# A change to a kernel

A Trainium2 kernel in raw Bass. Each change is traced through the code before it is run; then its result is given, and at the end why.

## The inputs

From the reference program:

~~~python
D_MODEL = 1024
BATCH = 1
SEQ = 256
DEPTH = 2
DEC_BATCH = 1
DEC_SEQ = 1024
PAST_LEN = 128
HEAD_DIM = 64
D_MIX = D_MODEL
D_DIL = 3 * D_MIX // 8
D_NA = D_MIX // 4
D_CONV = D_MIX - D_DIL - D_NA
N_DIL_HEADS = D_DIL // HEAD_DIM
N_NA_HEADS = D_NA // HEAD_DIM
D_IN = 3 * D_MIX
CONV_WIDTH = 3
DIL_BRANCHES = ((128, 1), (512, 4), (2048, 16))
DIL_BLOCK = 128
GRID_W = 64
NA_ROWS = 8
NA_COLS = 16
NA_COL_BLOCK = 16
NA_KEY_COLS = 32
ROPE_THETA = 10000.0
D_FF = -(-8 * D_MODEL // (3 * 256)) * 256
RMS_EPS = 1e-6
kernel_name = 'hybrid_bidir_conv_dilated_natten_encoder'
_drawn_inputs = setup_inputs
def setup_inputs(seed: int = 0) -> dict:
    key = jax.random.key(seed)
    ks = jax.random.split(key, 14)
    nrm = lambda k, shape, scale: jax.random.normal(k, shape, jnp.float32) * scale
    gain = lambda k: 1.0 + 0.05 * jax.random.normal(k, (DEPTH, D_MODEL), jnp.float32)
    return {
        'x_prompt': nrm(ks[0], (BATCH, SEQ, D_MODEL), 1.0),
        'x_sample': nrm(ks[1], (DEC_BATCH, DEC_SEQ, D_MODEL), 1.0),
        'g_pre_mix': gain(ks[2]),
        'w_in': nrm(ks[3], (DEPTH, D_MODEL, D_IN), D_MODEL ** -0.5),
        'conv_w': nrm(ks[4], (DEPTH, CONV_WIDTH, D_CONV), CONV_WIDTH ** -0.5),
        'rpb': nrm(ks[5], (DEPTH, N_NA_HEADS, 2 * NA_ROWS - 1, 2 * NA_COLS - 1), 0.2),
        'w_out': nrm(ks[6], (DEPTH, D_MIX, D_MODEL), D_MIX ** -0.5),
        'g_post_mix': gain(ks[7]),
        'g_pre_ffn': gain(ks[8]),
        'w_gate': nrm(ks[9], (DEPTH, D_MODEL, D_FF), D_MODEL ** -0.5),
        'w_up': nrm(ks[10], (DEPTH, D_MODEL, D_FF), D_MODEL ** -0.5),
        'w_down': nrm(ks[11], (DEPTH, D_FF, D_MODEL), D_FF ** -0.5),
        'g_post_ffn': gain(ks[12]),
    }
def setup_inputs(seed=0):
    import zlib
    import numpy as np
    out = dict(_drawn_inputs(seed))
    spreads = {}
    factors = {}
    for name, (base, spread) in spreads.items():
        noise = np.random.default_rng([zlib.crc32(name.encode()), seed]).standard_normal(out[name].shape)
        drawn = base * np.exp(spread * noise) if base else spread * noise
        out[name] = __import__('jax').numpy.asarray(drawn.astype(out[name].dtype))
    for name, factor in factors.items():
        out[name] = (out[name] * factor).astype(out[name].dtype)
    return out
~~~

## The kernel

This version passes the check below. Parts that the changes do not touch are left out, as marked.

~~~python
from contextlib import ExitStack
import numpy as np
import concourse.bass as bass
from concourse import mybir
F32 = mybir.dt.float32
F32R = mybir.dt.float32r
ALU = mybir.AluOpType
ACT = mybir.ActivationFunctionType
P = 128
DEPTH = 2
D = 1024
KT = D // P
S_SAMPLE, S_PROMPT = 1024, 256
T = S_SAMPLE + S_PROMPT
CHUNKS = ((0, 512), (512, 512), (1024, 256))
NCH = len(CHUNKS)
TILES = T // P
HD = 64
# ... lines 19 to 21 left out
FT = D_FF // P
GRID_W, NA_ROWS, NA_COLS = 64, 8, 16
EPS = 1e-6
SCRATCH = 256
# ... lines 26 to 33 stand in the diff
    if i < 2:
        return 0, 4
    if i >= 6:
        return 4, 4
    return i - 2, 5
NA_UNITS = [(i, h) + na_keys(i) for i in range(TILES) for h in range(2)]
NU = len(DIL_UNITS)
NP = NU // 2
BLOCKS = 5
DIL = (0, 1, 2)
# ... lines 44 to 50 stand in the diff
SUM_BANK = 7
WARM = 20
CONV_AT = (1, 513, S_SAMPLE + 2)
STAGES = FT // 2
# ... lines 55 to 60 stand in the diff
    starts = [0]
    for u in units:
        starts.append(starts[-1] + len(quads(u[3])))
    return starts
class Numbered(dict):
    def __init__(self, keys):
        super().__init__()
        for key in keys:
            assert key not in self, key
# ... lines 70 to 102 left out
for L in range(DEPTH):
# ... lines 104 to 126 left out
LOADED, BEFORE, holder, count = {}, {}, {}, {}
for unit in WEIGHTS:
    s = SLOT[unit]
    count[s] = count.get(s, 0) + 1
# ... lines 131 to 135 left out
def gate_up(L, s, c=None):
# ... lines 137 to 142 left out
def last_stage(L):
    first = first_block(L + 1) if L + 1 < DEPTH else []
# ... lines 145 to 149 left out
    for L in range(DEPTH):
# ... lines 151 to 163 left out
DN_AT = {g: n for n, g in enumerate(DN)}
# ... lines 165 to 173 left out
    for L in range(DEPTH):
# ... lines 175 to 186 left out
for L in range(DEPTH):
# ... lines 188 to 195 left out
def earlier(event):
    same = [ev for ev in EVENTS if ev[1] == event[1]]
    at = same.index(event)
# ... lines 199 to 212 left out
    for L in range(DEPTH):
# ... lines 214 to 225 left out
ON_VECTOR = [(-1, "x", 0), (-1, "x", 1)] + [(2 * L + 1, "x", 0) for L in range(DEPTH - 1)]
# ... lines 227 to 229 left out
Z_LAST = [(2 * DEPTH - 1, "x", c, k) for c in range(NCH) for k in range(KT)]
Z_HALF = Numbered(Z_STEPS + Z_LAST)
Z = Numbered(Z_STEPS + Z_LAST)
XHI = Numbered([q for q in SQUARE if q[1] == "x"])
XLO = Numbered([q for q in SQUARE if q[1] == "x"])
# ... lines 235 to 240 stand in the diff
    inv = (f(1.0) / (f(10000.0) ** (np.arange(0, HD, 2, dtype=f) / f(HD)))).astype(f)
    ang = (np.arange(S_SAMPLE, dtype=f)[None, :] * inv[:, None]).astype(f)
    cos, sin = np.cos(ang).astype(f), np.sin(ang).astype(f)
# ... lines 244 to 252 stand in the diff
    cmask = np.tile(np.where(ok, 0.0, MASKED).astype(f), (2, 1))
    eye_ones = np.concatenate([np.eye(P, dtype=f), np.ones((P, P), f)], 1)
    return np.ascontiguousarray(np.concatenate([cos128, sin128, log, cmask], 1)), eye_ones
def build(nc, xt, w_in, w_out, w_gate, w_up, w_down, gains, conv_w, rpb, tables, small, mixed,
          parked, out):
    with ExitStack() as ctx:
        at = [SCRATCH]
        def place(name, shape, dt=F32, offset=None):
            size = int(np.prod(shape[1:])) * 4
            if offset is None:
                offset, at[0] = at[0], at[0] + (size + 31) // 32 * 32
            assert offset + size <= TOP, (name, offset + size)
            return nc.alloc_sbuf_tensor_at(name, shape, dt, offset=offset)
        XH = [place(f"XH{c}", [P, KT, n], F32R) for c, (t0, n) in enumerate(CHUNKS)]
        x_at = at[0]
        XL = [place(f"XL{c}", [P, KT, n], F32R) for c, (t0, n) in enumerate(CHUNKS)]
        X = [place(f"X{c}", [P, KT, n], offset=x_at + KT * t0 * 4) for c, (t0, n) in enumerate(CHUNKS)]
        RS = place("RS", [P, T])
        w_at = at[0]
        at[0] += 5 * 8192
        EYE = place("EYE", [P, 2 * P])
        ident, ones = EYE[:, 0:P], EYE[:, P:2 * P]
# ... lines 275 to 279 left out
        base = at[0]
        slots = [w_at + 8192 * s for s in range(5)] + \
                [base + o for o in (91168, 57376, 65568, 73760, 82976)]
        WH = [place(f"WH{s}", [P, KT, P], F32R, offset=o) for s, o in enumerate(slots)]
        WL = [place(f"WL{s}", [P, KT, P], F32R, offset=o + 4096) for s, o in enumerate(slots)]
        RAW = [place(f"RAW{s}", [P, KT, P], offset=o + 4096) for s, o in enumerate(slots)]
        QH = place("QH", [P, T], F32R, offset=base)
        QL = place("QL", [P, T], F32R, offset=base + 5120)
        KH = place("KH", [P, T], F32R, offset=base + 10240)
        KL = place("KL", [P, T], F32R, offset=base + 15360)
# ... lines 290 to 311 stand in the diff
        SQ = {k: place(f"SQ{k}", [P, 2, 512], offset=base + o) for k, o in (("y", 40992), ("x", 45088))}
        SS2 = place("SS2", [P, 256], offset=base + 81952)
        SS = {k: place(f"SS{k}", [P, 512], offset=base + o) for k, o in (("y", 49184), ("x", 51232))}
        RT = [place(f"RT{i}", [P, 512], offset=base + 53280 + 2048 * i) for i in range(2)]
        HH = [place(f"HH{t}", [P, T], F32R, offset=base + 57376 + 5120 * t) for t in range(2)]
        HL = [place(f"HL{t}", [P, T], F32R, offset=base + 67616 + 5120 * t) for t in range(2)]
        HF = [place(f"HF{t}", [P, T], offset=base + 67616 + 5120 * t) for t in range(2)]
        SG = place("SG", [P, T], offset=base + 77856)
        PS = ctx.enter_context(nc.psum_tensor("PS", [P, 8, 512], F32))
        def sem(name):
            return ctx.enter_context(nc.semaphore(name))
# ... lines 323 to 331 left out
        s_tab = sem("tab")
        s_log = sem("log")
        s_bias_in = sem("bias_in")
# ... lines 335 to 347 left out
        s_stack_lo = sem("stack_lo")
        s_vt = sem("vt")
        s_vh = sem("vh")
# ... lines 351 to 356 stand in the diff
        s_ptl = sem("ptl")
        s_pv = sem("pv")
        s_recip = sem("recip")
# ... lines 360 to 362 left out
        s_yb = sem("yb")
# ... lines 364 to 379 left out
        s_add = sem("add")
# ... lines 381 to 383 left out
        s_half = sem("half")
# ... lines 385 to 406 left out
            key = (e, kind, c, k)
            return (s_addv, ADD_V[key]) if key[:3] in ON_VECTOR else (s_add, ADD[key])
        def conv_out(c):
# ... lines 410 to 415 stand in the diff
            views = {"k": w_in, "q": w_in, "v": w_in, "c": w_in, "h": w_in, "b": w_in, "o": w_out,
                     "g": w_gate, "u": w_up, "d": w_down}
            def column(kind, i):
                if kind in "kqv":
                    part = "qkv".index(kind)
                    return part * 3 + i if i in DIL else 9 + part * 2 + i - 3
# ... lines 422 to 424 left out
            def load(unit):
                L, kind, i = unit
                s = SLOT[unit]
                if BEFORE[unit] is not None:
                    sp.wait_ge(s_group, final(BEFORE[unit]))
                sp.dma_start(RAW[s][:, :, :].rearrange("p t n -> p (t n)"),
                             views[kind][L, column(kind, i), :, :]).then_inc(s_load[s], 16)
            def chunk_of(flat, c):
                t0, n = CHUNKS[c]
# ... lines 434 to 440 stand in the diff
                sp.wait_ge(s_drained, DRAIN[key])
                if SWAP[key] > 1:
                    sp.wait_ge(s_rope, SWAP[key] - 1)
                SWAP.step(key)
                for q in range(4):
                    o = q ^ 1
                    sp.dma_start(SW[32 * o:32 * o + 32, 0:n], RAW_OF[part][32 * q:32 * q + 32, span(c)]) \
                        .then_inc(s_swap, 16)
            def residual(e, c):
                L = e // 2
                sp.wait_ge(s_group, GROUP[(L, "u", FT - 1, c) if e % 2 else (L, "o", KT - 1, c)])
                if e:
                    sp.wait_ge(s_zst[c], 16 * e)
                src = chunk_of(xt if e == 0 else parked[(e - 1) % 2], c)
                sp.dma_start(X[c][:, :, :].rearrange("p t n -> p (t n)"), src).then_inc(s_res[c], 16)
            def store(e, c):
                sp.wait_ge(s_z, Z[e, "x", c, KT - 1])
# ... lines 458 to 460 left out
            def store_last(e, c):
                n = CHUNKS[c][1]
                for k in range(0, KT, 2):
                    sp.wait_ge(s_z, Z[e, "x", c, k + 1])
                    sp.dma_start(chunk_of(out, c)[:, k * n:(k + 2) * n],
                                 stream(e)[c][:, k:k + 2, :].rearrange("p t n -> p (t n)")) \
                        .then_inc(s_zst[c], 16)
            def taps(L, j):
                if L + j:
                    sp.wait_ge(s_tap, 3 * (3 * L + j))
                sp.dma_start(CW, conv_w[L, j, :, :]).then_inc(s_cw, 16)
# ... lines 472 to 478 stand in the diff
                    rows = slice(1, 15) if half == 0 else slice(0, 14)
                    for h in range(2):
                        sp.dma_start(EB[64 * half:64 * half + 64, h, :, :], rpb[L, 2 * j + h, :, rows, :]) \
                            .then_inc(s_bias_in, 16)
            load((0, "k", 0))
            sp.dma_start(G[:, :], gains).then_inc(s_gains, 16)
            for i in range(4):
                sp.dma_start(ACC[0][:, 2 * i:2 * i + 2, :].rearrange("p t n -> p (t n)"),
# ... lines 487 to 492 left out
            sp.dma_start(EYE[:, :], small).then_inc(s_small, 16)
# ... lines 494 to 496 left out
            for L in range(DEPTH):
# ... lines 498 to 537 left out
                sp.wait_ge(s_stack_lo, STACK_LO[L, "q", 4, 2])
                load((L, "o", 4))
                sp.wait_ge(s_yout, 16 * 4 * (L + 1))
                sp.wait_ge(s_cout, 32 * 2 * (L + 1))
                for c, (t0, n) in enumerate(CHUNKS):
                    sp.wait_ge(s_drained, DRAIN[L, "b", 2, c])
# ... lines 544 to 550 left out
                sp.wait_ge(s_masked, NU * (BLOCKS * L + 5))
                load((L, "o", 7))
                sp.wait_ge(s_pv, NP * (BLOCKS * L + 5))
                load((L, "g", 0))
                sp.wait_ge(s_yb, 2 * TILES * (BLOCKS * L + 5))
# ... lines 556 to 576 left out
                if L + 1 < DEPTH:
# ... lines 578 to 582 left out
                    sp.wait_ge(s_h, HID[L, FT - 1, 2])
# ... lines 584 to 593 left out
            for c in range(NCH):
                sp.wait_ge(s_zst[c], 16 * (2 * DEPTH + (KT // 2 - 1 if c == 2 else 0)))
        @block.gpsimd
        def _(pool):
            def low(unit):
# ... lines 599 to 602 left out
            def add(e, kind, c, k):
# ... lines 604 to 626 left out
            def scale_taps(L, j):
                pool.wait_ge(s_tap, 3 * (3 * L + j + 1))
                for c in range(NCH):
                    own = TA[:, CONV_AT[c] - 1:CONV_AT[c] - 1 + CHUNKS[c][1]]
                    nc.gpsimd.tensor_tensor(own, own, RS[:, span(c)], ALU.mult) \
                        .then_inc(s_scaled_y, SCALED_Y.step((L, j, c)))
            def mixed_low(L, c, m):
                b0, b1 = MIXED_PIECES[m]
                pool.wait_ge(s_mhi, MIXED[L, c, m])
                src = YB[:, span(c)] if b0 == LAST else conv_out(c) if b1 == KT else X[c][:, b0:b1, :]
# ... lines 637 to 639 left out
                nc.gpsimd.tensor_tensor(dst, src, high_part.bitcast(F32), ALU.subtract).then_inc(s_mlo, 1)
# ... lines 641 to 755 left out
        def _(act):
            def high(unit):
# ... lines 758 to 761 left out
            def square(src, e, kind, c, k):
# ... lines 763 to 774 left out
                nc.scalar.activation(dst, src, ACT.Square).then_inc(s_sq, SQUARE.step((e, kind, c, k)))
# ... lines 776 to 798 left out
            def split(L, part, b, c):
                key = (L, part, b, c)
                if b in DIL:
# ... lines 802 to 804 left out
                if part == "k" and c == 0:
                    if b:
                        act.wait_ge(s_scored, NU * (BLOCKS * L + b))
                    else:
                        act.wait_ge(s_xl, XLO[2 * L - 1, "x", 2, KT - 1])
                        for cc in range(NCH) if L else ():
                            act.wait_ge(s_zst[cc], 16 * 2 * L)
# ... lines 812 to 822 stand in the diff
                first = NU * nb
                def exp(u):
                    i, h, k0, nkt = units[u]
                    act.wait_ge(s_masked, first + u + 1)
                    nc.scalar.activation(PR[:, u % 2, 0:nkt * P], PR[:, u % 2, 0:nkt * P], ACT.Exp,
                                         scale=-1.0, bias=NM[:, u % 4:u % 4 + 1],
                                         accum_out=SM[:, u % 4:u % 4 + 1]).then_inc(s_exped, 1)
                def across(pair):
# ... lines 831 to 838 stand in the diff
                    for g, (a, n) in enumerate(quads(units[u][3])):
                        act.wait_ge(s_tp, tp + starts[u] + g + 1)
                        nc.scalar.activation(
                            PT[u % 2][:, 0, a:a + n, :].rearrange("p t q -> p (t q)"),
                            PS[:, 4 + g, 0:n * P], ACT.Copy).then_inc(s_pth, 1)
                    if u + 1 < NU:
                        exp(u + 1)
                    beside(u)
                across(NP - 1)
            def store_block(L, b):
                act.wait_ge(s_yb, 2 * TILES * (BLOCKS * L + b + 1))
                act.dma_start(mixed[b, :, :], YB[:, :]).then_inc(s_yout, 16)
# ... lines 851 to 854 left out
            def mixed_high(L, c, m):
                b0, b1 = MIXED_PIECES[m]
                if b0 == LAST:
                    act.wait_ge(s_yb, 2 * (TILES * (BLOCKS * L + LAST) + min(4 * c + 4, TILES)))
                    src, dst = YB[:, span(c)], XH[c][:, b0, :]
                elif b1 == KT:
                    act.wait_ge(s_drained, DRAIN[L, "b", 2, c])
                    src, dst = conv_out(c), XH[c][:, b0, :]
                else:
                    act.wait_ge(s_mload[c], 32 * (L + 1))
                    src, dst = X[c][:, b0:b1, :], XH[c][:, b0:b1, :]
                nc.scalar.activation(dst, src, ACT.Copy).then_inc(s_mhi, MIXED.step((L, c, m)))
            def out_drain(L, c, i):
                e, n = 2 * L, CHUNKS[c][1]
                ps = PS[:, OUT_BANK(c, i), 0:n]
                act.wait_ge(s_group, GROUP[L, "o", i, c])
                square(ps, e, "y", c, i)
                nc.scalar.activation(YO[c][:, i, :], ps, ACT.Copy).then_inc(s_yo, YO_DONE.step((L, "o", i, c)))
# ... lines 873 to 1087 left out
        def _(dve):
            def add_square(e, kind, c, k):
# ... lines 1090 to 1093 left out
                nc.vector.tensor_tensor(SS[kind][:, 0:n], SS[kind][:, 0:n], SQ[kind][:, k % 2, 0:n],
                                        ALU.add).then_inc(s_addv, ADD_V.step((e, kind, c, k)))
            def step(e, c, k):
# ... lines 1097 to 1102 left out
                if k < KT:
# ... lines 1104 to 1107 left out
                    nc.vector.tensor_tensor(z, z, X[c][:, k, :], ALU.add).then_inc(s_z, Z.step(key))
# ... lines 1109 to 1121 left out
            def drain(L, part, i, c):
# ... lines 1123 to 1136 left out
                ps = PS[:, bank_of(*key), 0:CHUNKS[c][1]]
# ... lines 1138 to 1146 left out
                else:
                    own = TA[:, CONV_AT[c] - 1:CONV_AT[c] - 1 + CHUNKS[c][1]]
                    ins = nc.vector.tensor_tensor(conv_out(c), ps, own, ALU.mult)
                ins.then_inc(s_drained, DRAIN.step(key))
            def rope(L, part, b, c):
                key = (L, part, b, c)
                n = CHUNKS[c][1]
                raw = RAW_OF[part][:, span(c)]
# ... lines 1155 to 1163 left out
                nc.vector.tensor_tensor(raw, raw, SW[:, 0:n], ALU.add).then_inc(s_rope, ROPE.step(key))
            def low(L, part, b, c):
# ... lines 1166 to 1168 left out
                nc.vector.tensor_tensor(dst[:, span(c)], RAW_OF[part][:, span(c)],
                                        high_part[:, span(c)].bitcast(F32), ALU.subtract) \
                    .then_inc(s_stack_lo, STACK_LO.step(key))
            def tap(L, j, n):
                if n == 0:
                    dve.wait_ge(s_cw, 16 * (3 * L + j + 1))
                    dve.wait_ge(s_drained, DRAIN[L, "h", j, 2])
                    nc.vector.tensor_scalar(TA[:, 0:T + 1], TC[:, 1:T + 2], CW[:, 1:2], None, ALU.mult) \
                        .then_inc(s_tap, 1)
                    return
                at = (None, 0, 2)[n]
# ... lines 1180 to 1190 stand in the diff
                units, starts, tp = units_of(b), quad_starts(units_of(b)), TP_BASE[nb]
                first = NU * nb
                def mask(u):
                    i, h, k0, nkt = units[u]
                    if u == 0 and b not in DIL:
                        dve.wait_ge(s_biased, 5 * (2 * L + b - 2))
                    dve.wait_ge(s_scored, first + u + 1)
# ... lines 1198 to 1206 stand in the diff
                    nc.vector.tensor_tensor(YS[0:HD, :, :], ps[:, :, 1, :], YS[0:HD, :, :], ALU.add) \
                        .then_inc(s_summed, 1)
                    dve.wait_ge(s_summed, 2 * (NP * nb + pair) + 1)
                    nc.vector.tensor_tensor(YS[0:HD, :, :], ps[:, :, 0, :], YS[0:HD, :, :], ALU.add) \
                        .then_inc(s_summed, 1)
                def y(pair):
                    i = units[2 * pair][0]
                    if pair == 0 and b:
                        dve.wait_ge(s_yout, 16 * (4 * L + b))
                    dve.wait_ge(s_summed, 2 * (NP * nb + pair + 1))
# ... lines 1217 to 1227 stand in the diff
                    for g, (a, n) in enumerate(quads(units[u][3])):
                        dve.wait_ge(s_pth, tp + starts[u] + g + 1)
                        high = PT[u % 2][:, 0, a:a + n, :].rearrange("p t q -> p (t q)")
                        nc.vector.tensor_tensor(
                            PT[u % 2][:, 1, a:a + n, :].rearrange("p t q -> p (t q)"),
                            PS[:, 4 + g, 0:n * P], high.bitcast(F32), ALU.subtract) \
# ... lines 1234 to 1238 left out
                    if u % 2:
                        a = u % 4 - 1
                        dve.wait_ge(s_exped, first + u + 1)
                        nc.vector.reciprocal(RC[:, :, :], SM[:, a:a + 2].unsqueeze(2).to_broadcast([P, 2, HD])) \
                            .then_inc(s_recip, 1)
                    beside(u)
# ... lines 1245 to 1252 stand in the diff
                t = i if i < 8 else i - 8
                e = 6 + 2 * (na_keys(i)[0] % 8 - t)
                return EB[:, h, e:e + 2 * nkt, :].rearrange("p r k -> p (r k)")
            def masked_biases(L, j):
                dve.wait_ge(s_bias_in, 16 * (9 * L + 4 * (j + 1) + 1))
                e3 = EB[:, :, :, :].rearrange("p h r k -> p (h r) k")
                nc.vector.tensor_tensor(e3, e3, CMASK[:, :].unsqueeze(1).to_broadcast([P, 28, GRID_W]),
                                        ALU.add).then_inc(s_biased, 1)
            def inner_biases(L, j):
# ... lines 1262 to 1265 left out
                nc.vector.memset(IB[0:64, :, 8:10, :], MASKED).then_inc(s_biased, 1)
                nc.vector.memset(IB[64:128, :, 0:1, :], MASKED).then_inc(s_biased, 1)
                nc.vector.memset(IB[64:128, :, 9:10, :], MASKED).then_inc(s_biased, 1)
# ... lines 1269 to 1281 left out
            def accumulate(L, s, c, k):
# ... lines 1283 to 1286 left out
                ps = PS[:, bank_of(*key), 0:CHUNKS[c][1]]
# ... lines 1288 to 1304 left out
            for L in range(DEPTH):
                for c in range(NCH):
                    for part in "qv" if L and c == 0 else "kqv":
                        drain(L, part, 0, c)
                    if c < 2:
                        rope(L, "k", 0, c)
                        if c:
                            low(L, "k", 0, 0)
                            low(L, "q", 0, 0)
                        rope(L, "q", 0, c)
                low(L, "k", 0, 1)
                low(L, "q", 0, 1)
                for b in range(BLOCKS):
                    nb = BLOCKS * L + b
                    steps = fill_steps(L, b)
                    cover = cover_groups(L, b)
                    if b == LAST:
# ... lines 1322 to 1328 stand in the diff
                        if L:
                            dve.wait_ge(s_zst[2], 16 * 2 * L)
                        for col in (0, S_SAMPLE + 1, T + 2):
                            nc.vector.memset(TC[:, col:col + 1], 0.0).then_inc(s_edge, 1)
                        dve.wait_ge(s_log, 16 * (L + 1))
# ... lines 1334 to 1443 left out
        def _(pe):
# ... lines 1445 to 1448 left out
            def tiles(key, ts, order=tuple(range(KT))):
                c, s = key[3], SLOT[key[:3]]
                out = PS[:, bank_of(*key), 0:CHUNKS[c][1]]
                for t in ts:
                    k = order[t]
                    last = products(out, WH[s][:, k, :], WL[s][:, k, :], XH[c][:, k, :], XL[c][:, k, :],
                                    t == 0, t == KT - 1)
                if t == KT - 1:
                    last.then_inc(s_group, GROUP.step(key))
# ... lines 1458 to 1464 left out
            def sum_squares(e, kind, c):
# ... lines 1466 to 1468 left out
                for j in range(CHUNKS[c][1] // P):
                    last = nc.tensor.matmul(PS[:, SUM_BANK, j:j + 1], sums(e, kind, c)[:, j * P:(j + 1) * P],
                                            ones[:, 0:1], start=True, stop=True)
                last.then_inc(s_sumd, SUMMED.step((e, kind, c)))
            def spread(e, kind, c):
                pe.wait_ge(s_inverted, INVERTED[e, kind, c])
                for j in range(CHUNKS[c][1] // P):
                    last = nc.tensor.transpose(PS[:, SUM_BANK, j * P:(j + 1) * P],
                                               RI[:, j:j + 1].to_broadcast([P, P]), ident)
                last.then_inc(s_spread, SPREAD.step((e, kind, c)))
# ... lines 1479 to 1501 left out
            def cover(L, b, c, ts=range(KT)):
                key = (L,) + COVER[b] + (c,)
                if ts[0] == 0:
# ... lines 1505 to 1507 left out
                            pe.wait_ge(s_rstd, RSTD[2 * L - 1, "x", 2])
                        else:
                            drained((L, "vq"[c], 0, 1))
# ... lines 1511 to 1522 stand in the diff
                units, starts, tp = units_of(b), quad_starts(units_of(b)), TP_BASE[nb]
                first = NU * nb
                def scores(pair):
                    i, _, k0, nkt = units[2 * pair]
                    if pair:
# ... lines 1528 to 1533 stand in the diff
                            for h in range(2):
                                own = slice(HD * h, HD * h + HD)
                                last = nc.tensor.matmul(PS[:, 2 * h + a // 4, 0:n * P],
# ... lines 1537 to 1542 stand in the diff
                    pe.wait_ge(s_exped, first + u + 1)
                    if u:
                        pe.wait_ge(s_ptl, tp + starts[u])
                    else:
                        drained((L,) + COVER[b] + (1,))
                    for g, (a, n) in enumerate(quads(nkt)):
                        for j in range(n):
                            last = nc.tensor.transpose(
                                PS[:, 4 + g, j * P:(j + 1) * P],
                                PR[:, u % 2, (a + j) * P:(a + j + 1) * P], ident)
                        last.then_inc(s_tp, 1)
                def values(pair):
                    i, _, k0, nkt = units[2 * pair]
# ... lines 1556 to 1565 stand in the diff
                    pe.wait_ge(s_recip, NP * nb + pair + 1)
                    pe.wait_ge(s_summed, 2 * (NP * nb + pair + 1))
                    nc.tensor.transpose(PS[:, Y_BANK, 0:P], RC[:, :, :].rearrange("p h d -> p (h d)"), ident) \
                        .then_inc(s_rb, 1)
                steps, holder = fill_steps(L, b), (L,) + COVER[b] + (2,)
                def fill(u):
# ... lines 1572 to 1574 left out
                    if t0 == 0:
                        before = fill_groups(L, b).index(key)
                        drained(fill_groups(L, b)[before - 1] if before else holder)
# ... lines 1578 to 1588 stand in the diff
                    turn(u)
                    if u % 2 == 0 and u + 2 < NU:
                        scores(u // 2 + 1)
# ... lines 1592 to 1598 left out
                values(NP - 1)
# ... lines 1600 to 1604 left out
            def output_group(L, c, i, ts):
# ... lines 1606 to 1610 left out
                if i == 0:
                    pe.wait_ge(s_mlo, MIXED[L, c, len(MIXED_PIECES) - 1 if ts[-1] > 3 else 1])
# ... lines 1613 to 1627 left out
            def gate_up_group(key, event=None):
# ... lines 1629 to 1631 left out
                first = n % (2 * FT * NCH)
                if first < 4:
                    pe.wait_ge(s_yo, YO_DONE[L, "o", first + 2, 2])
# ... lines 1635 to 1639 left out
            def down_groups(L, s, c):
# ... lines 1641 to 1643 left out
                for k in range(KT):
                    key = (L, "d", s, c, k)
                    at = DN_AT[key]
                    if at % (STAGES * NCH * KT) >= 3:
                        pe.wait_ge(s_acc, ACC_DONE[DN[at - 3]])
                    for t in range(2):
                        w = SLOT[L, "d", 2 * s + t]
                        last = products(PS[:, bank_of(*key), 0:n], WH[w][:, k, :], WL[w][:, k, :],
                                        HH[t][:, t0:t0 + n], HL[t][:, t0:t0 + n], t == 0, t == 1)
                    last.then_inc(s_group, GROUP.step(key))
# ... lines 1654 to 1730 left out
def bank_of(L, kind, i, c, k=0):
# ... lines 1732 to 1740 left out
def kernel(x_prompt, x_sample, g_pre_mix, w_in, conv_w, rpb, w_out, g_post_mix,
# ... lines 1742 to 1748 left out
    def units(w):
# ... lines 1750 to 1758 left out
    tables, small = constants()
# ... lines 1760 to 1765 left out
    parked = [nc.dram_tensor(f"parked{i}", [P, KT * T], F32, kind="Internal").ap() for i in range(2)]
# ... lines 1767 to 1773 left out
~~~

## The check

Each version is built for the chip and then run in the instruction-level simulator with its race detector on. The run must end, and the outputs must be finite and agree with the reference within bounds. A version can fail by a data race, a semaphore race, a deadlock, NaN or inf, wrong values, a read of memory that it has not written, or a refusal by the build. The simulator fills memory that was never written with NaN and refuses most reads of bytes that still belong to an earlier tile.

## Change 1, to the kernel above

~~~diff
--- before.py
+++ after.py
@@ -26,8 +26,10 @@
 MASKED = -1e30
 SCALE = HD ** -0.5
 TOP = 229247
-DIL_UNITS = [(i, h, 0, 8) for i in range(8) for h in range(2)] + \
+DIL_UNITS = [(i, h, 4 * (i // 4), 6) for i in range(8) for h in range(2)] + \
             [(i, h, 8, 2) for i in (8, 9) for h in range(2)]
+STEP = 4
+HALF_S = S_SAMPLE // 2
 def na_keys(i):
     if i >= 8:
         return 8, 2
@@ -44,7 +46,8 @@
 LAST = 4
 MIXED_ORDER = (0, 1, 2, 3, 5, 6, 7, LAST)
 MIXED_PIECES = ((0, 2), (2, 4), (5, 7), (7, 8), (LAST, LAST + 1))
-VBANKS = ((0, 0, 4), (1, 4, 4), (3, 8, 2))
+V_TILES = ((0, 0, (0, 1, 2, 3)), (1, 0, (4, 5, 6, 7)), (3, 0, (8, 9)))
+V_STEPPED = ((2, 0, ((0, 1), (1, 1), (2, 1), (3, 1))), (6, 0, ((0, 0), (1, 0))), (6, 2 * P, ((2, 0), (3, 0))))
 FILL_BANK = 7
 Y_BANK = 6
 COVER_BANKS = (5, 4, FILL_BANK)
@@ -55,6 +58,14 @@
 END = STAGES - 1
 def quads(nkt):
     return [(a, min(4, nkt - a)) for a in range(0, nkt, 4)]
+def half_of(i):
+    return divmod(i, STEP)
+def v_groups(b):
+    return V_TILES + V_STEPPED if b in DIL else V_TILES
+LOG_BESIDE = (HALF_S + 3, HALF_S + 3 + P + 3)
+LOG_STEPPED = (LOG_BESIDE[1] + P + 3, LOG_BESIDE[1] + P + 3 + P)
+LOG_PROMPT = LOG_STEPPED[1] + P
+NLOG = LOG_PROMPT + 3 * P
 def units_of(b):
     return DIL_UNITS if b in DIL else NA_UNITS
 def quad_starts(units):
@@ -235,6 +246,9 @@
 TP_BASE = [0]
 for nb in range(DEPTH * BLOCKS):
     TP_BASE.append(TP_BASE[-1] + quad_starts(units_of(nb % BLOCKS))[-1])
+V_BASE = [0]
+for nb in range(DEPTH * BLOCKS):
+    V_BASE.append(V_BASE[-1] + len(v_groups(nb % BLOCKS)))
 MIXED = Numbered([(L, c, n) for L in range(DEPTH) for c in range(NCH) for n in range(len(MIXED_PIECES))])
 def constants():
     f = np.float32
@@ -244,9 +258,18 @@
     cos, sin = (np.concatenate([t, t[:, :S_PROMPT]], 1) for t in (cos, sin))
     cos128 = np.concatenate([cos] * 4, 0)
     sin128 = np.concatenate([-sin, sin, -sin, sin], 0)
-    d = np.abs(np.arange(1920)[None, :] - 896 - np.arange(P)[:, None])
-    count = (d <= 64).astype(int) + ((d % 4 == 0) & (d <= 256)) + (d % 16 == 0)
-    log = np.where(count > 0, np.log(np.maximum(count, 1)), MASKED).astype(f)
+    q = np.arange(P)[:, None]
+    def log_count(d):
+        d = np.abs(d)
+        count = (d <= 64).astype(int) + ((d % 4 == 0) & (d <= 256)) + (d % 16 == 0)
+        return np.where(count > 0, np.log(np.maximum(count, 1)), MASKED).astype(f)
+    own = np.arange(HALF_S + 3)[None, :] - 3 - STEP * q
+    beside = [np.arange(P + 3)[None, :] - 3 + first - STEP * q for first in (HALF_S, -P)]
+    stepped = [STEP * (np.arange(P)[None, :] + first - q) for first in (P, -P)]
+    prompt = np.arange(3 * P)[None, :] - P - q
+    log = np.concatenate([log_count(own)] + [np.where(d % STEP, log_count(d), f(MASKED)) for d in beside]
+                         + [log_count(d) for d in stepped] + [log_count(prompt)], 1)
+    assert log.shape[1] == NLOG
     qc = np.arange(GRID_W)
     start = np.clip(qc - NA_COLS // 2, 0, GRID_W - NA_COLS)
     ok = (qc[None, :] >= start[:, None]) & (qc[None, :] < start[:, None] + NA_COLS)
@@ -290,22 +313,24 @@
         V = place("V", [P, TILES, 2, P], F32R, offset=base + 20480)
         YB = place("YB", [P, T], offset=base + 30720)
         TC = place("TC", [P, T + 4], offset=base + 35840)
-        PR = place("PR", [P, 2, 1024], offset=base + 40992)
-        pt = (w_at + 4 * 8192, base + 49184)
-        PT = [place(f"PT{i}", [P, 2, 8, P], F32R, offset=o) for i, o in enumerate(pt)]
+        PR = place("PR", [P, 2, 6 * P], offset=base + 40992)
+        pt = (w_at + 4 * 8192, base + 51232)
+        PT = [place(f"PT{i}", [P, 2, 6, P], F32R, offset=o) for i, o in enumerate(pt)]
+        VS = [place(f"VS{i}", [P, n, 2, P], F32R, offset=o)
+              for i, (n, o) in enumerate(((4, base + 47136), (2, w_at + 4 * 8192 + 6144), (2, base + 95872)))]
         RAW_OF = {part: place("R" + part, [P, T], offset=base + 57376 + 5120 * n)
                   for n, part in enumerate("kqv")}
         TA = place("TA", [P, T + 4], offset=base + 72736)
         SW = place("SW", [P, 512], offset=base + 77888)
-        TAB = place("TAB", [P, 2 * T + 1920], offset=base + 79936)
+        TAB = place("TAB", [P, 2 * T + NLOG], offset=base + 79936)
         COS, SIN, LOG = TAB[:, 0:T], TAB[:, T:2 * T], TAB[:, 2 * T:]
         CMASK = place("CMASK", [P, GRID_W], offset=base + 82080)
         EB = place("EB", [P, 2, 14, GRID_W], offset=base + 82976)
         IB = place("IB", [P, 2, 10, GRID_W], offset=base + 90176)
-        STAT = place("STAT", [P, 16], offset=base + 97856)
-        NM, SM, CW = STAT[:, 0:4], STAT[:, 4:8], STAT[:, 12:15]
-        YS = place("YS", [P, 2, P], offset=base + 97920)
-        RC = place("RC", [P, 2, HD], offset=base + 98944)
+        STAT = place("STAT", [P, 16], offset=base + 97920)
+        NM, SM, NM_OWN, CW = STAT[:, 0:4], STAT[:, 4:8], STAT[:, 8:12], STAT[:, 12:15]
+        YS = place("YS", [P, 2, P], offset=base + 97984)
+        RC = place("RC", [P, 2, HD], offset=base + 99008)
         YO = [place(f"YO{c}", [P, KT, CHUNKS[c][1]], offset=base + o)
               for c, o in enumerate((0, 16384, 32768))]
         ACC = [place(f"ACC{c}", [P, KT, n], offset=base + KT * t0 * 4) for c, (t0, n) in enumerate(CHUNKS)]
@@ -351,6 +376,7 @@
         s_vl = sem("vl")
         s_scored = sem("scored")
         s_masked = sem("masked")
+        s_own = sem("own")
         s_exped = sem("exped")
         s_tp = sem("tp")
         s_pth = sem("pth")
@@ -410,6 +436,17 @@
             return TC[:, CONV_AT[c]:CONV_AT[c] + CHUNKS[c][1]]
         def span(c):
             return slice(CHUNKS[c][0], CHUNKS[c][0] + CHUNKS[c][1])
+        def stepped(flat, half, r):
+            return flat[:, HALF_S * half:HALF_S * half + HALF_S].rearrange("p (j r) -> p r j", r=STEP)[:, r, :]
+        def v_home(g, tiles):
+            return V[:, tiles[0]:tiles[0] + len(tiles), :, :] if g < len(V_TILES) else VS[g - len(V_TILES)][:, :, :, :]
+        def values_of(b, i, k0, a, h):
+            if b not in DIL or i >= 8 or a < 4:
+                return V[:, k0 + a, h, :]
+            half, r = half_of(i)
+            if a == 4:
+                return V[:, 4 - half, h, :]
+            return VS[0][:, r, h, :] if half == 0 else VS[1 + r // 2][:, r % 2, h, :]
         block = ctx.enter_context(nc.Block())
         @block.sync
         def _(sp):
@@ -434,7 +471,7 @@
                 return flat[:, KT * t0:KT * (t0 + n)]
             def load_tables(L):
                 sp.dma_start(TAB[:, 0:2 * T], tables[:, 0:2 * T]).then_inc(s_tab, 16)
-                sp.dma_start(LOG, tables[:, 2 * T:2 * T + 1920]).then_inc(s_log, 16)
+                sp.dma_start(LOG, tables[:, 2 * T:2 * T + NLOG]).then_inc(s_log, 16)
             def swap(L, part, b, c):
                 n = CHUNKS[c][1]
                 key = (L, part, b, c)
@@ -472,7 +509,7 @@
             def biases(L, j):
                 if j == 0:
                     sp.wait_ge(s_rope, ROPE[L, "q", 2, 2])
-                    sp.dma_start(CMASK[:, :], tables[:, 2 * T + 1920:]).then_inc(s_bias_in, 16)
+                    sp.dma_start(CMASK[:, :], tables[:, 2 * T + NLOG:]).then_inc(s_bias_in, 16)
                 else:
                     sp.wait_ge(s_masked, NU * (BLOCKS * L + 3 + j))
                 for half in range(2):
@@ -812,11 +849,11 @@
                 dst = KH if part == "k" else QH
                 nc.scalar.activation(dst[:, span(c)], RAW_OF[part][:, span(c)], ACT.Copy) \
                     .then_inc(s_stack_hi, STACK_HI.step(key))
-            def split_v(nb):
-                for g, (bank, a, n) in enumerate(VBANKS):
-                    act.wait_ge(s_vt, 3 * nb + g + 1)
-                    ps = PS[:, bank, 0:n * P].rearrange("p (t h d) -> p t h d", h=2, d=HD)
-                    nc.scalar.activation(V[:, a:a + n, :, 0:HD], ps, ACT.Copy).then_inc(s_vh, 1)
+            def split_v(nb, which):
+                for g, (bank, at, ts) in list(enumerate(v_groups(nb % BLOCKS)))[which]:
+                    act.wait_ge(s_vt, V_BASE[nb] + (g + 1 if g < 4 else len(v_groups(nb % BLOCKS))))
+                    ps = PS[:, bank, at:at + len(ts) * P].rearrange("p (t h d) -> p t h d", h=2, d=HD)
+                    nc.scalar.activation(v_home(g, ts)[:, :, :, 0:HD], ps, ACT.Copy).then_inc(s_vh, 1)
             def attention(L, b, beside):
                 nb = BLOCKS * L + b
                 units, starts, tp = units_of(b), quad_starts(units_of(b)), TP_BASE[nb]
@@ -831,8 +868,9 @@
                     act.wait_ge(s_pv, NP * nb + pair + 1)
                     ps = PS[HD:P, Y_BANK, :].rearrange("p (h m q) -> p h m q", h=2, m=2)
                     nc.scalar.activation(YS[0:HD, :, :], ps[:, :, 0, :], ACT.Copy).then_inc(s_across, 1)
-                split_v(nb)
+                split_v(nb, slice(0, 4))
                 exp(0)
+                split_v(nb, slice(4, None))
                 for u in range(NU):
                     if u and u % 2 == 0:
                         across(u // 2 - 1)
@@ -1180,11 +1218,12 @@
                 dve.wait_ge(s_tap, 3 * (3 * L + j) + n)
                 nc.vector.scalar_tensor_tensor(TA[:, 0:T + 1], TC[:, at:at + T + 1], CW[:, at:at + 1],
                                                TA[:, 0:T + 1], ALU.mult, ALU.add).then_inc(s_tap, 1)
-            def split_v(nb):
-                for g, (bank, a, n) in enumerate(VBANKS):
-                    dve.wait_ge(s_vh, 3 * nb + g + 1)
-                    ps = PS[:, bank, 0:n * P].rearrange("p (t h d) -> p t h d", h=2, d=HD)
-                    nc.vector.tensor_tensor(V[:, a:a + n, :, HD:P], ps, V[:, a:a + n, :, 0:HD].bitcast(F32),
+            def split_v(nb, which):
+                for g, (bank, at, ts) in list(enumerate(v_groups(nb % BLOCKS)))[which]:
+                    dve.wait_ge(s_vh, V_BASE[nb] + (g + 1 if g < 4 else len(v_groups(nb % BLOCKS))))
+                    ps = PS[:, bank, at:at + len(ts) * P].rearrange("p (t h d) -> p t h d", h=2, d=HD)
+                    home = v_home(g, ts)
+                    nc.vector.tensor_tensor(home[:, :, :, HD:P], ps, home[:, :, :, 0:HD].bitcast(F32),
                                             ALU.subtract).then_inc(s_vl, 1)
             def attention(L, b, table, beside, last_cover):
                 nb = BLOCKS * L + b
@@ -1198,9 +1237,26 @@
                     if u >= 2:
                         dve.wait_ge(s_tp, tp + starts[u - 1])
                     ps = PS[:, 2 * (u % 2):2 * (u % 2) + 2, :].rearrange("p b n -> p (b n)")
+                    if b in DIL and i < 8:
+                        mask_halves(u, ps)
+                        return
                     nc.vector.tensor_tensor_reduce(PR[:, u % 2, 0:nkt * P], ps[:, 0:nkt * P],
                                                    table(i, h, nkt), -1.0, 3e38, ALU.add, ALU.min,
                                                    NM[:, u % 4:u % 4 + 1]).then_inc(s_masked, 1)
+                def mask_halves(u, ps):
+                    i, n = units[u][0], u % 4
+                    half, r = half_of(i)
+                    low, high = LOG_BESIDE[half] + 3 - r, LOG_STEPPED[half]
+                    nc.vector.tensor_tensor_reduce(PR[:, u % 2, 0:HALF_S], ps[:, 0:HALF_S],
+                                                   LOG[:, 3 - r:3 - r + HALF_S], -1.0, 3e38, ALU.add, ALU.min,
+                                                   NM_OWN[:, n:n + 1]).then_inc(s_own, 1)
+                    dve.wait_ge(s_own, 16 * (DIL[-1] + 1) * L + 16 * b + u + 1)
+                    other = slice(HALF_S, HALF_S + 2 * P)
+                    tab = LOG[:, low:2 * high - low].rearrange("p (m n) -> p m n", m=2)[:, :, 0:P]
+                    nc.vector.tensor_tensor_reduce(PR[:, u % 2, other].rearrange("p (m n) -> p m n", m=2),
+                                                   ps[:, other].rearrange("p (m n) -> p m n", m=2),
+                                                   tab, -1.0, NM_OWN[:, n:n + 1], ALU.add, ALU.min,
+                                                   NM[:, n:n + 1]).then_inc(s_masked, 1)
                 def add_parts(pair):
                     dve.wait_ge(s_across, NP * nb + pair + 1)
                     ps = PS[0:HD, Y_BANK, :].rearrange("p (h m q) -> p h m q", h=2, m=2)
@@ -1217,11 +1273,13 @@
                     dve.wait_ge(s_rb, NP * nb + pair + 1)
                     for h in range(2):
                         own = slice(HD * h, HD * h + HD)
-                        nc.vector.tensor_tensor(YB[own, i * P:(i + 1) * P], PS[own, Y_BANK, 0:P], YS[0:HD, h, :],
+                        to = stepped(YB, *half_of(i)) if b in DIL and i < 8 else YB[:, i * P:(i + 1) * P]
+                        nc.vector.tensor_tensor(to[own, :], PS[own, Y_BANK, 0:P], YS[0:HD, h, :],
                                                 ALU.mult).then_inc(s_yb, 1)
                 mask(0)
                 mask(1)
                 drain(*last_cover)
+                split_v(nb, slice(4, None))
                 for u in range(NU):
                     if u > 1 and u % 2:
                         y(u // 2 - 1)
@@ -1245,8 +1303,8 @@
                 add_parts(NP - 1)
                 y(NP - 1)
             def dil_table(i, h, nkt):
-                t = i if i < 8 else i - 8
-                return LOG[:, 896 - P * t:896 - P * t + nkt * P]
+                at = LOG_PROMPT + P * (9 - i)
+                return LOG[:, at:at + nkt * P]
             def na_table(i, h, nkt):
                 if 2 <= i < 6:
                     return IB[:, h, :, :].rearrange("p r k -> p (r k)")
@@ -1322,7 +1380,7 @@
                         masked_biases(L, 1)
                         inner_biases(L, 1)
                     drain(*cover[0])
-                    split_v(nb)
+                    split_v(nb, slice(0, 4))
                     drain(*cover[1])
                     if b == 0:
                         dve.wait_ge(s_sq, SQUARE[2 * L - 1, "x", 2, KT - 1])
@@ -1511,12 +1569,12 @@
                     elif c == 2:
                         drained(fill_groups(L, b - 1)[-1])
                 tiles(key, ts)
-            def turn_v(nb):
-                for bank, a, n in VBANKS:
-                    for j in range(n):
-                        t = a + j
-                        last = nc.tensor.transpose(PS[:, bank, j * P:(j + 1) * P],
-                                                   RAW_OF["v"][:, t * P:(t + 1) * P], ident)
+            def turn_v(nb, which):
+                raw = RAW_OF["v"]
+                for bank, at, ts in v_groups(nb % BLOCKS)[which]:
+                    for j, t in enumerate(ts):
+                        src = raw[:, t * P:(t + 1) * P] if t in range(TILES) else stepped(raw, t[1], t[0])
+                        last = nc.tensor.transpose(PS[:, bank, at + j * P:at + (j + 1) * P], src, ident)
                     last.then_inc(s_vt, 1)
             def attention(L, b):
                 nb = BLOCKS * L + b
@@ -1528,6 +1586,9 @@
                         pe.wait_ge(s_masked, first + 2 * pair)
                     if pair in (0, 4, 8):
                         pe.wait_ge(s_stack_lo, STACK_LO[(L, "k", b, 1) if pair == 0 else (L, "q", b, pair // 4)])
+                    if b in DIL and i < 8:
+                        scores_halves(pair)
+                        return
                     for a, n in quads(nkt):
                         keys = slice((k0 + a) * P, (k0 + a + n) * P)
                         for m, (q, k) in enumerate(((QH, KH), (QH, KL), (QL, KH))):
@@ -1537,6 +1598,19 @@
                                                         q[own, i * P:(i + 1) * P], k[own, keys],
                                                         start=m == 0, stop=m == 2)
                                 if m == 2 and a + n == nkt:
+                                    last.then_inc(s_scored, 1)
+                def scores_halves(pair):
+                    half, r = half_of(units[2 * pair][0])
+                    for part, (bank, at, n) in enumerate(((0, 0, HALF_S), (1, 0, P), (1, P, P))):
+                        for m, (q, k) in enumerate(((QH, KH), (QH, KL), (QL, KH))):
+                            keys = (k[:, HALF_S * half:HALF_S * half + HALF_S],
+                                    k[:, (4 - half) * P:(5 - half) * P], stepped(k, 1 - half, r))[part]
+                            for h in range(2):
+                                own = slice(HD * h, HD * h + HD)
+                                last = nc.tensor.matmul(PS[:, 2 * h + bank, at:at + n],
+                                                        stepped(q, half, r)[own, :], keys[own, :],
+                                                        start=m == 0, stop=m == 2)
+                                if m == 2 and part == 2:
                                     last.then_inc(s_scored, 1)
                 def turn(u):
                     i, h, k0, nkt = units[u]
@@ -1556,10 +1630,12 @@
                     if nb + pair:
                         pe.wait_ge(s_yb, 2 * (NP * nb + pair))
                     pe.wait_ge(s_ptl, tp + starts[2 * pair + 2])
+                    if pair == 0:
+                        pe.wait_ge(s_vl, V_BASE[nb + 1])
                     for h in range(2):
                         for a in range(nkt):
                             last = nc.tensor.matmul(PS[:, Y_BANK, 2 * P * h:2 * P * h + 2 * P],
-                                                    V[:, k0 + a, h, :], PT[h][:, :, a, :],
+                                                    values_of(b, i, k0, a, h), PT[h][:, :, a, :],
                                                     start=a == 0, stop=a == nkt - 1)
                     last.then_inc(s_pv, 1)
                 def spread_recip(pair):
@@ -1578,11 +1654,15 @@
                         pe.wait_ge(s_lo, SPLIT[key[:3]])
                     tiles(key, range(t0, t1))
                 drained((L, "v", b, 2))
-                turn_v(nb)
+                turn_v(nb, slice(0, 4))
                 cover(L, b, 1)
-                pe.wait_ge(s_vl, 3 * nb + 3)
+                pe.wait_ge(s_vl, V_BASE[nb] + min(4, len(v_groups(b))))
                 scores(0)
                 cover(L, b, 2)
+                if b in DIL:
+                    if nb:
+                        pe.wait_ge(s_yb, 2 * NP * nb)
+                    turn_v(nb, slice(4, None))
                 for u in range(NU):
                     if u and u % 2 == 0:
                         values(u // 2 - 1)
~~~

### Trace

1. Hunks in order.
 - `DIL_UNITS` becomes six key tiles for i<8; new `STEP`, `HALF_S`.
 - `VBANKS` becomes `V_TILES` plus `V_STEPPED` (bank 2, bank 6 twice); `half_of`, `v_groups`, LOG offsets; `V_BASE`.
 - `constants()` rebuilds `log`.
 - PR and PT shrink; `VS` is new; TAB, STAT, YS, RC resized or moved; `NM_OWN`; `s_own`.
 - Helpers `stepped`, `v_home`, `values_of`; DMA widths use NLOG.
 - ACT and DVE `split_v` are cut in two; `mask_halves`; strided `y`; `dil_table`.
 - PE `turn_v(which)`, `scores_halves`, waits in `values` and `attention`.

2. SBUF sizes.
 - PR: 2*768*4 = 6144, 40992 to 47136. VS0: 4096, to 51232. PT1: 2*6*128*4 = 6144, to 57376, where `RAW_OF["k"]` starts.
 - PT0 ends 6144 into slot 4; VS1 takes 2048 and ends at 8192, the old PT0 end.
 - NLOG: 515+131+131+128+128+384 = 1417, equal to LOG_PROMPT 1033 + 384. TAB is 3977*4 = 15908, from 79936 to 95844. VS2 runs 95872 to 97920, STAT to 97984, YS to 99008, RC to 99520.
 - The top rises by 64 bytes. Printed bytes below `base`: 256+81920+5120+40960+1024 = 129280, so the top is 228800 plus lines 275 to 279, against TOP 229247. That leaves 447 bytes for tiles whose sizes are left out; gains of 64 columns would take 256. The total cannot be formed exactly.

3. Is the table right? A query is 512*half+4j+r.
 - Own keys: column 3-r+c gives c-3+3-r-4j = c-r-4j, correct.
 - Beside, half 0: tile 4, first = 512. Half 1: tile 3, keys 384 on, first = -128. Both match `(4 - half)*P`. Multiples of 4 are masked there and appear in the stepped part, so nothing counts twice. Non-multiples need only |d|<=64, inside one tile.
 - Stepped: 4*(c±128-j), correct.
 - `tab`, half 0, r=0: low 518, high 777, pitch 259, end 1036. Half 1, r=3: low 646, high 905, pitch 259, end 1164. Both are below 1417, and the second row begins at `high`.
 - Prompt: i=9 starts at offset 0 (c-P-q), i=8 at P (c-q), width 256 of 384. Exact.

4. Mask and softmax. The first reduce writes PR[0:512] and NM_OWN; DVE waits `s_own`. Its count is 48L+16b+u+1: u=0,b=0,L=0 gives 1; u=15,b=2 gives 48; L=1 starts at 49, matching 16 increments per dilated block. The second reduce takes NM_OWN as a [P,1] initial value, so NM is the minimum over all 768. The explicit wait matters, since the Trainium skill says on its Vector engine page that a statistic used as the next instruction's scalar is read stale without one. There is one PSUM tensor input per instruction. PR reuse is behind the unchanged `s_tp` wait. Whether the builder takes an AP as the initial value is not shown; a pointer scalar is an ordinary Vector operand.

5. Scores. Part 0 fills bank 2h; parts 1 and 2 share bank 2h+1, at columns 0 and 128. Does part 2's `start` destroy part 1? Its clear touches bits, not data, as the Trainium skill's PSUM page states, and the loop finishes part 1's m=0..2 for both heads before part 2 starts. Each head gets one `s_scored` increment, at part 2, m=2. Pair 0 needs q chunk 0 and k chunks 0 and 1: `low` issues k0, q0, k1, q1 and the wait is on k chunk 1. Pair 4 is i=4, half 1, waiting on q chunk 1. Sound.

6. V groups and counts. A dilated block has 6, a neighbourhood block 3, and V_BASE sums these.
 - PE: groups 0 to 3 in banks 0,1,3,2, one `s_vt` each, later two in bank 6. ACT waits base+1..4, then base+6 for both of the last two, so PE no longer writes bank 6 when ACT reads it. DVE waits `s_vh` base+6 for both, so ACT is out of bank 6 too.
 - `scores(0)` writes banks 0 to 3 after `s_vl` base+4 (3 in a neighbourhood block).
 - `values(0)` writes bank 6 after `s_vl` V_BASE[nb+1].
 - Bank 2 is a new target: for b>0 its last reader is the previous block's mask(19), which precedes exp and the final `values` on PE; for b=0 `drained((L, "v", b, 2))` stands in front.
 - Bank 6 against the previous `y`: `s_yb` 2*10*nb is the exact final total. For nb=0 the v drain stands before it.

7. Is there a cycle? PE: scores(0), cover 2, `s_yb`, turn_v(4:), turn(0). DVE: mask 0, mask 1, cover drain, split_v(4:). ACT: split_v(0:4), exp(0), split_v(4:). exp(0) needs only mask(0); turn_v(4:) needs only the prior block's y; turn(0) needs exp(0). ACT handles the late groups before PT, and DVE before its loop. No cycle.

8. Lifetime of the VS bytes.
 - VS0 covers SQ "x" slot 1 and SS "y". At b=0 DVE's explicit `s_sq` wait comes after `split_v(nb, slice(0, 4))`. Does VS0 race with squares? DVE's write waits `s_vh`, a later ACT instruction on a strict FIFO engine. The adds read SQ before the RS that scales the v drain, and turn_v follows that drain. The drain's own waits are left out.
 - VS1 in slot 4 is written after `s_vt`, which follows every PE use of that slot up to cover 2, the same point where PT0 began.
 - VS2 meets slot 5's RAW/WL half, as STAT and YS already did; its SLOT timing is left out.
 - Across blocks ACT rewrites VS only after the new `s_vt`, behind the previous block's `values` on PE.
 - RAW "v" is now read after cover 2; next-block fills come later on PE and drain only after their group.

9. Value mapping. a=0..3 is V[k0+a], k0=4*half; a=4 is V[4-half]; a=5 for half 0 is VS0[r], made from (r, half 1); half 1 takes VS[1+r//2][r%2], made from (r, half 0). `(0, 1) in range(10)` is false, so tuples go to `stepped`. `quads(6)` gives (0,4),(4,2): two quads as before.

10. Output. `y` writes YB at stride 4, the inverse of the query order. Dilated blocks are stored only after all 20 `s_yb` pairs halves (2*TILES) arrive, so no chunk is read early; `mixed_high` reads YB only for LAST.

11. Forecast. The riskiest new access is the bank 6 staging of half-0 V; `s_yb` ahead of it and `s_vl` V_BASE[nb+1] behind it close it. Residual risk lies in the 447-byte allowance, the AP initial value and the VS0 overlap with SQ. No printed line fails, so a pass is expected.

Verdict before the run: it passes the check (chance of passing: 80 in 100).

### Result

The version passed the check.

## Why change 1 passed

A near version failed with a data race:

~~~text
PsumBankConflict: PSUM bank conflict (core 0): Activation READ(PS) and the earlier PE WRITE(PS) both use PSUM bank 6, partitions 0-31, and nothing orders them: the earlier instruction is PE instruction #364 and engine Activation is only synchronized with PE instructions through #362.
Prior Instruction I-11670 :  PE Matmult out=[dt.float32@PS_set+3456:[[4096, 128], [1, 128]]] in=[dt.float32@EYE_59_set:[[256, 128], [1, 128]], dt.float32@Rv_109_set+3:[[1280, 128], [4, 128]]] start_tensor_calc=True stop_tensor_calc=True is_transpose=True tile_size=(128, 128) tile_position=(0, 0)  update:S[vt]++1
[cut]
~~~

From that version to this one:

~~~diff
--- before.py
+++ after.py
@@ -852,5 +852,5 @@
             def split_v(nb, which):
                 for g, (bank, at, ts) in list(enumerate(v_groups(nb % BLOCKS)))[which]:
-                    act.wait_ge(s_vt, V_BASE[nb] + g + 1)
+                    act.wait_ge(s_vt, V_BASE[nb] + (g + 1 if g < 4 else len(v_groups(nb % BLOCKS))))
                     ps = PS[:, bank, at:at + len(ts) * P].rearrange("p (t h d) -> p t h d", h=2, d=HD)
                     nc.scalar.activation(v_home(g, ts)[:, :, :, 0:HD], ps, ACT.Copy).then_inc(s_vh, 1)
@@ -1221,5 +1221,5 @@
             def split_v(nb, which):
                 for g, (bank, at, ts) in list(enumerate(v_groups(nb % BLOCKS)))[which]:
-                    dve.wait_ge(s_vh, V_BASE[nb] + g + 1)
+                    dve.wait_ge(s_vh, V_BASE[nb] + (g + 1 if g < 4 else len(v_groups(nb % BLOCKS))))
                     ps = PS[:, bank, at:at + len(ts) * P].rearrange("p (t h d) -> p t h d", h=2, d=HD)
                     home = v_home(g, ts)
~~~

The change could most easily have broken in bank 6, which `V_STEPPED` gives to two groups: one at column 0, one at `2 * P`. The PE writes them back to back in `turn_v`, with one `s_vt` increment each.

In the near version, ACT waited for `V_BASE[nb] + g + 1`. At g = 4 that is met once the first bank-6 group is done, while the PE may still be transposing the second group into other columns of the bank. The message shows this: the write at `PS_set+3456` is 6 * 512 + 384, the second transpose of the last group, reading `Rv_109_set+3`, which is r = 3 of half 0. It is PE instruction #364, while Activation is synchronized only through #362, two transposes earlier.

The new wait, `(g + 1 if g < 4 else len(v_groups(nb % BLOCKS)))`, holds ACT until base + 6 for both groups. The same expression on `s_vh` keeps DVE's reads of bank 6 behind ACT's second copy. The message does not show that ACT/DVE pair; with the old DVE count it is a likely conflict (not run).

The deciding rule is in the message and on the Trainium skill's PSUM page: two engines on one bank and quadrant collide even at disjoint columns.

On a chip. No chip run of this version is shown, and a pass in the simulator leaves that open.

The trace in hindsight. The forecast was right. Step 6 decided it: "DVE waits `s_vh` base+6 for both, so ACT is out of bank 6 too", together with ACT's wait for base+6, names the very lines that the near version lacked. Step 11 credits the staging to `s_yb` and `s_vl` alone, although step 6 holds the closing waits.

Steps 2 and 8 lean on left-out lines: the tiles that must fit in 447 bytes, the drain's waits and the slot timing. Step 4 left open whether the builder takes an AP as the initial value. The pass settles these doubts for the build and the simulator: the layout fits, `NM_OWN` is accepted as the initial value, and the overlap of VS0 with SQ raises no race.

To carry over. When a change stages several groups in one PSUM bank and quadrant and the PE writes them back to back, check that each consumer's wait counts the last write to that bank, not just its own group's; check the second reading engine against the first in the same way.
